# A change to a kernel

A Trainium2 kernel in raw Bass. Each change is traced through the code before it is run; then its result is given, and at the end why.

## The inputs

From the reference program:

~~~python
D_MODEL = 1024
BATCH = 1
SEQ = 256
DEPTH = 1
D_MIX = D_MODEL
LRU_WIDTH = D_MIX // 4
LRU_BLOCKS = 4
LRU_CONV = 4
LRU_C = 8.0
HG_HEADS = 4
HG_DK = 64
HG_DV = 64
HG_CHUNK = 64
ATT_HEADS = 8
ATT_HD = 64
MOBA_BLOCK = 256
MOBA_TOPK = 3
Q_BLOCK = 64
D_FF = 4 * D_MODEL
EPS = 1e-6
NEG = -1e30
TINY = 1e-30
SPLITS = (LRU_WIDTH, LRU_WIDTH,
          HG_HEADS * HG_DK, HG_HEADS * HG_DK, HG_HEADS * HG_DV, HG_HEADS * HG_DV,
          ATT_HEADS * ATT_HD, ATT_HEADS * ATT_HD, ATT_HEADS * ATT_HD)
D_IN = sum(SPLITS)
D_OUT_CAT = LRU_WIDTH + HG_HEADS * HG_DV + ATT_HEADS * ATT_HD
GLA_HEADS = 4
GLA_DK = 128
GLA_DV = 256
GLA_RANK = 16
GLA_TAU = 16.0
GLA_CHUNK = 64
GLA_QK = GLA_HEADS * GLA_DK
GLA_V = GLA_HEADS * GLA_DV
SGU_GROUPS = 8
SGU_CH = D_MODEL // SGU_GROUPS
SGU_W = SGU_GROUPS * SGU_CH
SGU_CHUNK = 128
PEER_HEADS = 8
PEER_NKEYS = 128
PEER_NEXP = PEER_NKEYS * PEER_NKEYS
PEER_DQ = 256
PEER_TOPK = 16
PEER_BLOCK = 128
IN_WIDTH = sum(IN_SIZES)
def setup_inputs(seed=0):
    out = dict(first_inputs(seed))
    for name, value in second_inputs(seed + 1).items():
        if name != "x":
            out[name + "_2"] = value
    return out
def setup_inputs(seed=0):
    import zlib
    import numpy as np
    out = dict(_drawn_inputs(seed))
    spreads = {}
    factors = {'lru_ba': 8.0,
     'lru_bx': 8.0,
     'hg_norm_w': 4.724,
     'lru_out_norm': 2.936,
     'b_ada_2': 4.011,
     'norm1_w_2': 8.0,
     'b_alpha_2': 8.0,
     'gla_norm_w_2': 8.0,
     'sgu_ln_w_2': 8.0,
     'sgu_ln_b_2': 8.0,
     'sgu_b_2': 8.0,
     'norm2_w_2': 8.0,
     'peer_w_q_2': 8.0,
     'peer_keys1_2': 8.0,
     'peer_keys2_2': 8.0,
     'peer_down_2': 8.0,
     'peer_up_2': 8.0,
     'final_norm_w_2': 2.818}
    for name, (base, spread) in spreads.items():
        noise = np.random.default_rng([zlib.crc32(name.encode()), seed]).standard_normal(out[name].shape)
        drawn = base * np.exp(spread * noise) if base else spread * noise
        out[name] = __import__('jax').numpy.asarray(drawn.astype(out[name].dtype))
    for name, factor in factors.items():
        out[name] = (out[name] * factor).astype(out[name].dtype)
    return out
~~~

## The kernel

This version passes the check below. Parts that the changes do not touch are left out, as marked.

~~~python
import concourse.bass as bass
from concourse import mybir
from concourse.alu_op_type import AluOpType as ALU
from contextlib import ExitStack
import numpy as np
F32 = mybir.dt.float32
F32R = mybir.dt.float32r
U32 = mybir.dt.uint32
BF16 = mybir.dt.bfloat16
ACT = mybir.ActivationFunctionType
AX = mybir.AxisListType
P = 128
D = 1024
T = 256
TT = T // P
KC = D // P
EPS = 1e-6
TINY = 1e-30
NEXP_ROWS = 128
R = 4
N_IN_F, N_IN_M, N_WOUT, N_FFN, N_IN2_F, N_IN2_M, N_WOUT2, N_WQ, N_PEER = 8, 8, 8, 32, 8, 48, 8, 16, NEXP_ROWS
# ... lines 22 to 25 left out
T_FFN = T_WOUT + N_WOUT
T_IN2_F = T_FFN + 2 * N_FFN
T_IN2_M = T_IN2_F + N_IN2_F
T_WOUT2 = T_IN2_M + N_IN2_M
# ... lines 30 to 33 left out
HALF = N_PEER // 2
N_ADA = 48
ADA_FIRST = 40
ADA_IN_FFN = 9
GROUPS = ["mix_T", "in_M", "y_T", "wout", "mlp_T", "ffn", "in2_T", "m_sv", "m_su", "m_v", "m_r",
# ... lines 39 to 42 left out
def acc_freed(group, bank):
    before = GROUPS[:GROUPS.index(group)]
    if not before or group == "peer":
        return None
    if group == "in_M":
        return (("turned_lo", turn("mix", 4, 1)), ("gy_done", 1), ("ri_done", 1), ("ld_done", 1))[bank]
    if group == "wout":
# ... lines 50 to 56 stand in the diff
        return (("turned_lo", turn("mlp", 4, 3)), ("turned_lo", turn("mlp", 4, 4)), ("x1_done", 2), ("x1_done", 4))[bank]
    if group == "merged_T":
# ... lines 59 to 64 left out
def acc_filled(group, bank):
    before = GROUPS[:GROUPS.index(group)]
# ... lines 67 to 79 left out
F_ORDER = [0, 1, 2, 3, 6, 7, 4, 5, 8, 12, 9, 13, 10, 14, 11, 15]
# ... lines 81 to 83 left out
IN2_BANKS = [0, 1, 4, 5]
# ... lines 85 to 92 left out
def turn(name, per, n):
    return per * TURNS.index(name) + n
# ... lines 95 to 105 left out
    def sync(self):
        self.eng.wait_ge(self.sem, self.n)
def build(nc, x, stream, ada, cols, rows, lru_w, hgmask, causal, alibi, iota, walr, wup, sguw, keys, out):
    ctx = ExitStack()
    with ctx:
# ... lines 111 to 113 left out
        def S(name):
            if name not in sems:
                sems[name] = ctx.enter_context(nc.semaphore(name))
            return sems[name]
# ... lines 118 to 120 left out
        xhl = sb("xhl", [P, 2, KC, T], F32R)
        xh, xl = xhl[:, 0], xhl[:, 1]
        ua = sb("ua", [P, 2, T])
        uh = sb("uh", [P, 2, T], F32R)
        ul = sb("ul", [P, 2, T], F32R)
# ... lines 126 to 130 left out
        arena = sb("arena", [P, 32768])
# ... lines 132 to 139 left out
        top = [0]
        def take(n, *dims):
            a = arena[:, top[0]:top[0] + n]
            top[0] += n
            assert top[0] <= 32768, top[0]
            if len(dims) == 2:
                a = a.rearrange("p (a b) -> p a b", a=dims[0])
            if len(dims) == 3:
                a = a.rearrange("p (a b c) -> p a b c", a=dims[0], b=dims[1])
            return a
        xn = take(2048, TT, D)
        xg = take(2048, KC, T)
        tmp = take(1024)
# ... lines 153 to 157 left out
        zF = take(4096, 16, T)
        zM = take(2048, TT, D)
        y = take(2048, TT, D)
        adar = take(4096, R, 1024)
# ... lines 162 to 166 left out
        hk, hq, hb, h1, h2 = (take(512, 2, T) for _ in range(5))
# ... lines 168 to 171 left out
        ali = take(384)
        xg_, xn_ = (t_.rearrange("p a b -> p (a b)") for t_ in (xg, xn))
        sc, pp = (xg_[:, n:n + 768].rearrange("p (a b) -> p a b", a=2) for n in (0, 768))
        mix_r = xn_[:, 1536:1792]
        pT = xn_[:, 0:768].rearrange("p (a b) -> p a b", a=2)
        sg = xg_[:, 1536:2048].rearrange("p (a b) -> p a b", a=2)
        nmx, psm, prs = take(16), take(16), take(16)
# ... lines 179 to 206 stand in the diff
        top[0] = shared
        pq = take(4096, 16, T)
        top[0] = 16384
# ... lines 210 to 228 left out
        units3 = arena[:, :].rearrange("p (n t) -> p n t", t=T)
        fin_t = arena[:, 2048:4096].rearrange("p (a d) -> p a d", a=TT)
        fin_g = arena[:, 4096:5120]
        fin_w = arena[:, 5120:6144]
# ... lines 233 to 238 stand in the diff
            return h1f if h == 1 else h2f[:, TOT_AT[h]:TOT_AT[h] + 512 // h]
        def c_(name, j=None, n=1):
# ... lines 241 to 245 left out
        SS = dict(mix=0, lru=1, att=2, mlp=3, fin=4, n1=5, sgm=6, sgv=7, n2=8, last=9, sgs=10, out=10)
        RS_AT = 12
        raw_full = [S(f"raw_full{s}") for s in range(R)]
        ada_full = [S(f"ada_full{s}") for s in range(R)]
        hi_done, lo_done, tile_used = S("hi_done"), S("lo_done"), S("tile_used")
        acc_ready = S("acc_ready")
        ada_used = S("ada_used")
        block = ctx.enter_context(nc.Block())
        @block.sync
        def _(sp):
# ... lines 256 to 269 left out
            sp.dma_start(tmp, rows[:, 0:D].to_broadcast([P, D])).then_inc(S("consts1_in"), 16)
            sp.dma_start(ali, alibi).then_inc(S("consts1_in"), 16)
            sp.dma_start(gate1, rows[:, 5 * D:6 * D].to_broadcast([P, D])).then_inc(S("gate1_b"), 16)
            def ada_tile(n, row=None, free=None):
                if free is None and n >= R:
                    free = n - R + 1
# ... lines 276 to 282 stand in the diff
                    ada_tile(n - T_IN_M)
                if n in range(T_WOUT, T_WOUT + R):
                    ada_tile(n - T_WOUT + R)
            for n in range(2 * R, 2 * R + 2):
                ada_tile(n)
# ... lines 288 to 303 left out
            sp.dma_start(wal.rearrange("p a b -> p (a b)"), walr).then_inc(S("consts2_in"), 16)
            sp.dma_start(wupt, wup).then_inc(S("consts2_in"), 16)
            sp.dma_start(rw.rearrange("p a b -> p (a b)"), rows[:, 2 * D:4 * D].to_broadcast([P, 2 * D]))\
                .then_inc(S("consts2_in"), 16)
# ... lines 308 to 323 stand in the diff
                    sp.wait_ge(S("ada_rows"), 2)
# ... lines 325 to 332 left out
            sp.wait_ge(S("turned_lo"), turn("wq", 4, 4))
# ... lines 334 to 355 left out
        def _(pool):
            def lo(slot, count):
                pool.wait_ge(hi_done, count)
                nc.gpsimd.tensor_tensor(wlo[:, slot, :], raw[:, slot, :], whi[:, slot, :].bitcast(F32),
                                        ALU.subtract).then_inc(lo_done, 1)
# ... lines 361 to 403 left out
            part = s_(SS["n2"])[:, 1:2]
# ... lines 405 to 414 left out
            for tt in range(TT):
                part, dst = s_(SS["last"])[:, tt:tt + 1], rs("out", tt)
# ... lines 417 to 424 left out
        def _(act):
# ... lines 426 to 430 left out
            def his(a, b):
                with act.Fori(0, (b - a) // R) as i:
                    for u in range(R):
                        hi((a + u) % R, i + (a + u) // R, i * R + (a + u + 1 - R))
                upper_of(b - (b - a) % R, b)
            def upper_of(a, b):
                for n in range(a, b):
                    hi(n % R, n // R, n + 1 - R)
# ... lines 439 to 495 left out
            act.wait_ge(S("in_f"), 4)
# ... lines 497 to 511 left out
            act.wait_ge(S("in_f"), 6)
            nc.scalar.activation(bank[7][:, :].rearrange("p (a b) -> p a b", a=2), zF[:, 6:8, :], ACT.Sigmoid)\
                .then_inc(S("f_sig"), 1)
            nc.scalar.activation(hk, zF[:, 6:8, :], ACT.Sigmoid, scale=-1.0).then_inc(S("k_sig"), 1)
            upper_of(R + 6, R + 8)
            act.wait_ge(S("in_f"), 8)
# ... lines 518 to 538 left out
            def head_exp(h):
                act.wait_ge(S("a_max"), h + 1)
                if h >= 2:
                    act.wait_ge(S("a_tr"), h - 1)
                for tt, (a, b) in enumerate(((0, 128), (128, 384))):
                    last = nc.scalar.activation(pp[:, h % 2, a:b], sc[:, h % 2, a:b], ACT.Exp,
                                                bias=nmx[:, 2 * h + tt:2 * h + tt + 1], scale=-1.0,
                                                accum_out=psm[:, 2 * h + tt:2 * h + tt + 1])
                last.then_inc(S("a_exp"), 1)
            def head_pT(h):
# ... lines 549 to 551 left out
                nc.scalar.activation(pT[:, h % 2, :], bank[3 if h < 6 else h - 2][:, 0:384], ACT.Copy).then_inc(S("a_pT"), 1)
            def y_upper(b):
                act.wait_ge(acc_ready, acc_filled("y_T", b))
                for j in range(2):
                    k = 2 * b + j
                    last = nc.scalar.activation(xh[:, k, :], bank[Y_BANKS[b]][:, j * T:(j + 1) * T], ACT.Copy,
                                                scale=c_("ygain", k))
# ... lines 559 to 582 stand in the diff
            upper_of(T_WOUT + 3, T_WOUT + 4)
            head_pT(5)
            head_exp(6)
            head_exp(7)
            head_pT(6)
            upper_of(T_WOUT + 4, T_WOUT + 5)
# ... lines 589 to 605 left out
            def unit(slot, used, n):
                act.wait_ge(tile_used, used)
                u_, w_ = bank[4 + slot][:, 0:T], bank[4 + slot][:, T:2 * T]
# ... lines 609 to 611 left out
                nc.scalar.activation(w_, u_, ACT.Square).then_inc(S("ffn_act"), 1)
# ... lines 613 to 643 left out
            def read_out(group, tiles_end, dst, func, sum_to=None):
                for b in range(4):
# ... lines 646 to 650 left out
                    last = nc.scalar.activation(dst[:, b // 2, (b % 2) * 512:(b % 2 + 1) * 512], bank[b][:, :],
                                                func, **extra)
# ... lines 653 to 661 stand in the diff
            his(T_IN2_M + 7, T_IN2_M + 8 + 3)
            read_out("m_sv", T_IN2_M + 8, msv, ACT.Gelu, st[:, 2 * SS["sgs"]:2 * SS["sgs"] + 4])
            upper_of(T_IN2_M + 11, T_IN2_M + 12)
            act.wait_ge(S("sg_mean"), 1)
            for tt in range(TT):
                nc.scalar.activation(xn[:, tt, :], msv[:, tt, :], ACT.Square, bias=s_(SS["sgm"])[:, tt:tt + 1],
# ... lines 668 to 670 left out
            for b in range(2):
                nc.scalar.activation(bank[6 + b][:, :], rw[:, 1, b * 512:(b + 1) * 512], ACT.Copy)\
                    .then_inc(S("rw_copied"), 1)
# ... lines 674 to 684 left out
            for p in range(2):
                nc.scalar.activation(heads(4 + p), t1[:, 2 * p:2 * p + 2, :], ACT.Ln, bias=1.0).then_inc(S("z_ln"), 1)
# ... lines 687 to 705 left out
            nc.scalar.activation(xn, mr, ACT.Sigmoid).then_inc(S("r_sig"), 1)
# ... lines 707 to 715 left out
            def merged_upper(b):
                tt, ks = b // 2, slice(4 * (b % 2), 4 * (b % 2) + 4)
                act.wait_ge(acc_ready, acc_filled("merged_T", b))
                nc.scalar.activation(xh[:, ks, tt * P:(tt + 1) * P], bank[4 + b][:, :].rearrange("p (a t) -> p a t", a=4),
                                     ACT.Copy).then_inc(S("turned_hi"), 1)
# ... lines 721 to 726 left out
            act.wait_ge(tile_used, T_IN2_M + 48)
# ... lines 728 to 751 left out
            def expert_units(c, i):
# ... lines 753 to 758 left out
                src = bank[(4 if c < HALF else 1) + c % 2][:, 0:T]
# ... lines 760 to 782 left out
            def expert_upper(c, i, ahead=True):
# ... lines 784 to 788 left out
                src = arena[:, c * T:(c + 1) * T] if i is None else arena[:, bass.ds(i * (R * T) + c * T, T)]
# ... lines 790 to 822 left out
        def _(pe):
# ... lines 824 to 870 left out
            def m_group(a, group, turned=None, before=lambda k: None, within={}):
                for k in range(KC):
                    before(k)
                    if turned and k % 2 == 0:
                        pe.wait_ge(S("turned_lo"), turn(turned, 4, k // 2 + 1))
                    def part(**kw):
                        m_tile((a + k) % R, a + k + 1, xh[:, k, :], xl[:, k, :], group if k == 0 else None,
                               final=(k == KC - 1), **kw)
                    if k in within:
                        part(banks=(0, 1), used=False)
                        within[k]()
                        part(banks=(2, 3))
                    else:
                        part()
# ... lines 885 to 952 left out
            def lru_gates():
                pe.wait_ge(S("consts1_in"), 64)
                pe.wait_ge(S("xc_done"), 1)
                for g in range(2):
                    for c in range(2):
                        for b in range(2):
                            ps = slice(64 * b, 64 * b + 64)
# ... lines 960 to 962 left out
            def level_scores(n):
                pe.wait_ge(S("h_qk"), n + 1)
                if n == 0:
                    pe.wait_ge(S("in_f"), N_IN_F)
# ... lines 967 to 980 left out
                for c in range(2):
                    for tt in range(TT):
                        dst, at = (2 * tt + c) * P, tt * P
                        for a in range(0, P, 2 * h):
                            ks = slice(at + a, at + a + h)
                            qs = ks if h == P else slice(at + a + h, at + a + 2 * h)
# ... lines 987 to 999 left out
            for n in range(N_IN_F):
                if n >= 2:
                    pe.wait_ge(S("in_f"), n - 1)
# ... lines 1003 to 1010 left out
            m_group(T_IN_M, "in_M",
                    before=lambda k: level_scores(k - 1) if k else None, within={KC - 1: lambda: level_scores(7)})
# ... lines 1013 to 1018 left out
            def ada_row(g):
# ... lines 1020 to 1035 stand in the diff
                    pe.wait_ge(S("a_pT"), h)
                for j in range(3):
# ... lines 1038 to 1055 left out
            def hg_values():
# ... lines 1057 to 1063 left out
                            last = nc.tensor.matmul(dst, attx[:, 2 * (h % 2) + h // 2, :], zM[:, 0, h * 64:(h + 1) * 64],
                                                    start=False, stop=True)
# ... lines 1066 to 1071 stand in the diff
                        last = nc.tensor.transpose(bank[Y_BANKS[b]][:, j * T + tt * P:j * T + (tt + 1) * P],
                                                   y[:, tt, k * P:(k + 1) * P], ident[:, :])
                last.then_inc(acc_ready, 1)
            def qk_tile(n):
                if n >= 2:
                    pe.wait_ge(S("in_f"), N_IN_F + n - 1)
# ... lines 1078 to 1080 left out
            qk_tile(0)
# ... lines 1082 to 1117 stand in the diff
                    a_turn(6)
                    a_turn(7)
# ... lines 1120 to 1170 left out
            for n in range(2):
                f_tile_wide((T_IN2_F + n) % R, T_IN2_F + n + 1, bank[2 + n][:, :], None if n else "in2")
            ada_columns(7)
            for n in range(2, N_IN2_F):
                pe.wait_ge(S("qk_out"), n - 1)
                f_tile_wide((T_IN2_F + n) % R, T_IN2_F + n + 1, bank[2 + n % 2][:, :])
# ... lines 1177 to 1194 stand in the diff
            def sgu_products(k):
                if k != 2:
# ... lines 1197 to 1199 left out
                pe.wait_ge(S("g_qk"), 4)
                for tt in range(TT):
                    for g in range(8):
                        last = nc.tensor.matmul(bank[4 + 2 * tt + g // 4][:, (g % 4) * P:(g % 4 + 1) * P], sgw[:, g, :],
                                                msv[:, tt, g * P:(g + 1) * P], start=True, stop=True)
                        if g % 4 == 3:
                            last.then_inc(S("sgu_mm"), 1)
            m_group(T_IN2_M + 24, "m_r", before=sgu_products)
            pe.wait_ge(S("sgu_done"), 4)
# ... lines 1209 to 1219 left out
            for tt in range(TT):
                for h in range(4):
                    if tt and h == 2:
                        pe.wait_ge(ada_used, N_ADA)
# ... lines 1224 to 1243 left out
            def wout2_part(k, banks):
                pe.wait_ge(S("turned_lo"), turn("merged", 4, 2 * (banks[-1] // 2) + k // 4 + 1))
# ... lines 1246 to 1357 left out
        def _(v):
            own = Steps(v, S("dve_steps"))
            tst, tsc, ttt, stt = nc.vector.tensor_tensor, nc.vector.tensor_scalar, nc.vector.tensor_tensor, \
# ... lines 1361 to 1364 left out
            def turned(name, gains, first=0, banks=range(4), at=range(8)):
                for b in banks:
                    v.wait_ge(S("turned_hi"), turn(name, 4, b + 1))
# ... lines 1368 to 1375 left out
                    last.then_inc(S("turned_lo"), 1)
            def turned_shifted(group, name, gains, shifts, at):
                for b in (0, 2):
                    v.wait_ge(acc_ready, acc_filled(group, b))
                    for j in range(2):
                        k = 2 * b + j
                        src = bank[at[b]][:, j * T:(j + 1) * T]
# ... lines 1383 to 1385 left out
            def turned_among(name, gains, banks):
                for b in banks:
                    v.wait_ge(S("turned_hi"), turn(name, 4, b + 1))
                    for j in range(2):
                        k = 2 * b + j
                        last = stt(xl[:, k, :], bank[T_BANKS[b]][:, j * T:(j + 1) * T], gains[:, k:k + 1],
                                   xh[:, k, :].bitcast(F32), ALU.mult, ALU.subtract)
                    last.then_inc(S("turned_lo"), 1)
# ... lines 1394 to 1401 stand in the diff
                    v.wait_ge(S("ada_cols"), g - 7)
                for j in range(2):
                    k = 2 * m + j
                    src = w_[:, j * 512:(j + 1) * 512]
                    if k == 0:
                        ins = tsc(acc_, src, sil[:, 0:1], None, ALU.mult)
                    else:
                        ins = stt(ada_sum(g) if k == KC - 1 else acc_, src, sil[:, k:k + 1], acc_, ALU.mult, ALU.add)
                    if j:
                        ins.then_inc(ada_used, 1)
                    else:
                        own(ins)
                        own.sync()
# ... lines 1415 to 1426 left out
            stt(tiny[:, 0:2], c_("lam"), -1.0, c_("lam"), ALU.mult, ALU.max).then_inc(S("lam_abs"), 1)
# ... lines 1428 to 1430 left out
            def in_f(n):
                v.wait_ge(tile_used, n + 1 if n < N_IN_F else T_IN_QK + n - N_IN_F + 1)
                k = F_ORDER[n]
                d_, src = zF[:, k, :], bank[4 + n % 2][:, 0:T]
                stt(d_, src, 0.125 if k in (8, 9, 10, 11) else 1.0, mix_r, ALU.mult, ALU.mult)\
                    .then_inc(S("in_f"), 1)
            def chunks(a, n, dst, done):
                with v.Fori(0, n // 2) as i:
                    for u in range(2):
                        v.wait_ge(tile_used, i * 2 + (a + u + 1))
                        d_ = dst[:, bass.ds(i * 2 + u, 1), :]
                        src = bank[4 + u][:, :].rearrange("p (a b t) -> p a t b", a=1, b=2)
                        nc.vector.tensor_reduce(d_, src, AX.X, ALU.add).then_inc(done, 1)
# ... lines 1444 to 1449 left out
            def two(t_):
                return t_[:, :].rearrange("p (a b) -> p a b", a=2)
# ... lines 1452 to 1458 left out
            def totals(h):
                even_odd = lambda t_: t_.rearrange("p (a two) -> p a two", two=2)
                src, copy_ = even_odd(tot(h)), even_odd(tot_copy(h))
# ... lines 1462 to 1473 left out
            v.wait_ge(S("in_f"), 2)
# ... lines 1475 to 1492 left out
            ttt(two(bank[1]), two(bank[1]), zF[:, 2:4, :], ALU.mult).then_inc(S("gy_arg"), 1)
# ... lines 1494 to 1497 left out
            ttt(ld, two(bank[3]), xc, ALU.mult).then_inc(S("ld_done"), 1)
# ... lines 1499 to 1504 left out
            ttt(gy, two(bank[1]), zF[:, 2:4, :], ALU.mult).then_inc(S("gy_done"), 1)
# ... lines 1506 to 1510 left out
            ttt(hq, two(bank[6]), zF[:, 4:6, :], ALU.mult).then_inc(S("h_qk"), 1)
# ... lines 1512 to 1514 left out
            def level_acc(n):
                for odd in range(2):
# ... lines 1517 to 1519 left out
                    src = bank[4 + odd][:, :].rearrange("p (a b) -> p a b", a=4)
                    dst = att[:, 4 * odd:4 * odd + 4, :]
                    mk = msk[:, min(n, 5):min(n, 5) + 1, :].bitcast(U32).to_broadcast([P, 4, P])
                    if n:
                        nc.vector.copy_predicated(dst, mk, src).then_inc(S("h_acc"), 1)
# ... lines 1525 to 1560 left out
            stt(lc, two(bank[0]), 1.0, lc, ALU.add, ALU.mult).then_inc(S("lru_m2"), 1)
# ... lines 1562 to 1565 left out
                    .then_inc(S("h_acc"), 1)
            def a_soft(h):
# ... lines 1568 to 1574 stand in the diff
                    last = nc.vector.tensor_reduce(nmx[:, 2 * h + tt:2 * h + tt + 1], sc[:, h % 2, a:b], AX.X, ALU.min)
                last.then_inc(S("a_max"), 1)
            def y_lower(b):
                v.wait_ge(S("turned_hi"), turn("y", 4, b + 1))
                for j in range(2):
                    k = 2 * b + j
                    last = stt(xl[:, k, :], bank[Y_BANKS[b]][:, j * T:(j + 1) * T], c_("ygain", k),
                               xh[:, k, :].bitcast(F32), ALU.mult, ALU.subtract)
                last.then_inc(S("turned_lo"), 1)
# ... lines 1584 to 1610 stand in the diff
                yv = y[:, tt, 256:512].rearrange("p (h e) -> p h e", h=4)
# ... lines 1612 to 1623 stand in the diff
            a_soft(6)
            a_soft(7)
# ... lines 1626 to 1674 left out
            def x2_add(tt):
                for b in (2 * tt, 2 * tt + 1):
                    filled("ffn", b, T_IN2_F)
                    stt(x_half(b), bank[b][:, :], rs("mlp", tt), x_half(b), ALU.mult, ALU.add).then_inc(S("x2_done"), 1)
# ... lines 1679 to 1703 left out
            stt(gain[:, 0:8], mod[:, 8:16], 1.0, c_("n1"), ALU.add, ALU.mult).then_inc(S("gain_set"), 1)
# ... lines 1705 to 1707 left out
            def fin_scale(tt):
                stt(xres[:, tt, :], xres[:, tt, :], rs("fin", tt), tmp, ALU.mult, ALU.mult).then_inc(S("fin_done"), 1)
            def in2_f(n):
                v.wait_ge(tile_used, T_IN2_F + n + 1)
                nc.vector.tensor_reduce(qk[:, n, :], bank[2 + n % 2][:, :].rearrange("p (a t) -> p t a", a=2), AX.X,
                                        ALU.add).then_inc(S("qk_out"), 1)
# ... lines 1714 to 1716 left out
                in2_f(n)
# ... lines 1718 to 1727 stand in the diff
                gate_row(g, gate1, "gate1_b").then_inc(S("gate1_done"), 1)
# ... lines 1729 to 1737 stand in the diff
                    filled(group, b, tiles_end)
                    nc.vector.tensor_copy(dst[:, b // 2, (b % 2) * 512:(b % 2 + 1) * 512], bank[b][:, :])\
# ... lines 1740 to 1749 left out
            stt(t1, t2, -1.0, t2, ALU.mult, ALU.max).then_inc(S("z_abs"), 1)
            v.wait_ge(S("sg_mean"), 1)
            for tt in range(TT):
                v.wait_ge(S("squares"), squared("sgv", tt + 1))
                for b in range(2):
                    cs = slice(b * 512, (b + 1) * 512)
                    v.wait_ge(S("rw_copied"), b + 1)
# ... lines 1757 to 1760 left out
            for tt in range(TT):
                for b in range(2):
                    cs = slice(b * 512, (b + 1) * 512)
                    v.wait_ge(S("rw_copied"), b + 3)
# ... lines 1765 to 1791 left out
            for p in range(2):
                v.wait_ge(S("g_dec"), p + 3)
                ttt(t3[:, 2 * p:2 * p + 2, :], heads(6 + p), qk[:, 4 + 2 * p:6 + 2 * p, :], ALU.mult)\
                    .then_inc(S("g_qk"), 1)
# ... lines 1796 to 1801 left out
            ttt(t1[:, :, 0:P], bank[6][:, :].rearrange("p (a t) -> p a t", a=4), qk[:, 4:8, 0:P], ALU.mult)\
                .then_inc(S("g_qk"), 1)
            v.wait_ge(S("g_dec"), 7)
            stt(t1[:, :, P:T], bank[7][:, :].rearrange("p (a t) -> p a t", a=4), 128 ** -0.5, qk[:, 0:4, P:T],
                ALU.mult, ALU.mult).then_inc(S("g_qk"), 1)
            for tt in range(TT):
                for g in range(8):
                    if g % 4 == 0:
                        v.wait_ge(S("sgu_mm"), 2 * tt + g // 4 + 1)
                    cs = slice(g * P, (g + 1) * P)
                    last = stt(msu[:, tt, cs], bank[4 + 2 * tt + g // 4][:, (g % 4) * P:(g % 4 + 1) * P],
# ... lines 1813 to 1818 stand in the diff
                ttt(AT[:, 4 * tt:4 * tt + 4, :], bank[4 + tt][:, :].rearrange("p (a b) -> p a b", a=4),
# ... lines 1820 to 1823 left out
            v.wait_ge(S("r_sig"), 1)
# ... lines 1825 to 1831 stand in the diff
            v.wait_ge(S("roots"), rooted("gla"))
            for tt in range(TT):
                for h in range(4):
                    n = 4 * tt + h
                    last = stt(go[:, tt, h * T:(h + 1) * T], bank[4 + 2 * tt + h // 2][:, (h % 2) * T:(h % 2 + 1) * T],
# ... lines 1837 to 1839 left out
            v.wait_ge(S("sgu_done"), 4)
# ... lines 1841 to 1845 left out
            def merged_lower(b):
                tt, ks = b // 2, slice(4 * (b % 2), 4 * (b % 2) + 4)
                at = slice(tt * P, (tt + 1) * P)
                v.wait_ge(S("turned_hi"), turn("merged", 4, b + 1))
                ttt(xl[:, ks, at], bank[4 + b][:, :].rearrange("p (a t) -> p a t", a=4), xh[:, ks, at].bitcast(F32),
                    ALU.subtract).then_inc(S("turned_lo"), 1)
# ... lines 1852 to 1916 left out
            for tt in range(TT):
                ls = slice(8 * tt, 8 * tt + 8)
                e4 = eqs.rearrange("p (l k) n -> p l k n", l=8)
                for l in range(0, 8, 2):
                    hits = [bank[j][:, 0:8 * NPAIR].rearrange("p (k n) -> p k n", n=NPAIR) for j in range(4)]
                    for j in range(4):
                        ks = slice(8 * (j % 2), 8 * (j % 2) + 8)
# ... lines 1924 to 1926 left out
                    for j in range(4):
                        ks = slice(8 * (j % 2), 8 * (j % 2) + 8)
# ... lines 1929 to 2058 left out
def kernel(**inputs):
# ... lines 2060 to 2064 left out
    q2, k2, v2, r2, alr, su, sv, ga, gb = (w_in2[:, at[j]:at[j + 1]] for j in range(9))
    in_f = list(f_tiles(np.concatenate([w_in[:, 0:1024], w_in[:, 1536:2560]], 1))[F_ORDER])
# ... lines 2067 to 2099 left out
    arrays = {
        "x": a["x"][0].reshape(TT, P, D).transpose(1, 0, 2).reshape(P, TT * D),
        "stream": np.stack(tiles).reshape(T_END * P, D),
        "ada": w_ada,
        "cols": cols, "rows": rows, "lru_w": np.concatenate(lru, 1),
        "hgmask": np.concatenate(masks, 1).astype(np.uint32),
        "causal": (s <= t).astype(np.float32),
# ... lines 2107 to 2113 stand in the diff
    nc = bacc.Bacc("TRN2", target_bir_lowering=False, num_devices=1)
    args = {}
    for name, v_ in arrays.items():
        arrays[name] = v_ = np.ascontiguousarray(v_)
# ... lines 2118 to 2122 left out
~~~

## The check

Each version is built for the chip and then run in the instruction-level simulator with its race detector on. The run must end, and the outputs must be finite and agree with the reference within bounds. A version can fail by a data race, a semaphore race, a deadlock, NaN or inf, wrong values, a read of memory that it has not written, or a refusal by the build. The simulator fills memory that was never written with NaN and refuses most reads of bytes that still belong to an earlier tile.

## Change 1, to the kernel above

~~~diff
--- before.py
+++ after.py
@@ -50,7 +50,7 @@
         return (("turned_lo", turn("y", 4, 1)), ("turned_lo", turn("y", 4, 2)), ("a_raw", 6), ("a_pT", 6))[bank]
     last = before[-1]
     if last == "in2_T":
-        return (("xg_out", 1), ("xg_out", 2), ("qk_out", 7), ("qk_out", 8))[bank]
+        return (("turned_lo", turn("in2", 4, 1)), ("turned_lo", turn("in2", 4, 2)), ("qk_out", 7), ("qk_out", 8))[bank]
     if group == "mlp_T":
         return (("turned_lo", turn("y", 4, 3)), ("turned_lo", turn("y", 4, 4)), ("x1_done", 1), ("x1_done", 3))[bank]
     if group == "ffn":
@@ -179,28 +179,31 @@
         hss, hrs = take(8), take(8)
         top[0] = shared
         qk = take(2048, 8, T)
-        mv, mr, mga, msu = (take(2048, TT, D) for _ in range(4))
-        late_ada = top[0]
-        take(2048)
-        msv = take(2048, TT, D)
+        mv, mr, mga = (take(2048, TT, D) for _ in range(3))
+        spare = take(2048)
+        msu, msv = (take(2048, TT, D) for _ in range(2))
         t1, t2, t3, tG = (take(1024, 4, T) for _ in range(4))
-        adar2 = arena[:, late_ada:late_ada + 4096].rearrange("p (r n) -> p r n", r=R)
         def ada_sum(g):
             if g in (0, 1, 8, 9):
                 return gate2[:, (g % 2) * 512:(g % 2 + 1) * 512]
             if g >= 10:
-                return tmp[:, (g % 2) * 512:(g % 2 + 1) * 512]
+                return tG.rearrange("p a b -> p (a b)")[:, (g % 2) * 512:(g % 2 + 1) * 512]
             return ada_late[:, (g - 2) * 512:(g - 1) * 512]
         hkf, hqf, h1f, h2f = (t_.rearrange("p a b -> p (a b)") for t_ in (hk, hq, h1, h2))
         AT = take(1536, 12, P)
         go = take(2048, TT, D)
         rw = take(2048, 2, D)
         gla_w = tmp
+        late_ada = [b_[:, j * 1024:(j + 1) * 1024]
+                    for b_ in (spare, rw.rearrange("p a b -> p (a b)"), qk.rearrange("p a b -> p (a b)"),
+                               msv.rearrange("p a b -> p (a b)")) for j in range(2)]
         sgw = take(1024, 8, P)
         caus = take(128)
         wal = take(128, KC, 16)
-        wupt = t1.rearrange("p a b -> p (a b)")[0:16, 0:512]
-        alT = t1.rearrange("p a b -> p (a b)")[0:16, 512:768]
+        wupt = t1.rearrange("p a b -> p (a b)")[0:96, 0:512]
+        wup_hl = uh[0:96, :, :].rearrange("p a t -> p (a t)")
+        al_hl = ul[0:96, 0, :]
+        wal_hl = ul[:, 1, :].rearrange("p (k n) -> p k n", k=KC)
         gss, grs = take(8), take(8)
         gain = take(16)
         g_at = take(16, 8, 2)
@@ -233,6 +236,8 @@
         fin_o = arena[:, 6144:8192].rearrange("p (a d) -> p a d", a=TT)
         last_sq = arena[:, 8192:10240].rearrange("p (a d) -> p a d", a=TT)
         bank = [ctx.enter_context(nc.psum_tensor(f"bank{i}", [P, 512], F32)) for i in range(8)]
+        def score_bank(h):
+            return bank[1 + h % 2 if h < 6 else h - 2]
         def tot(h):
             return bank[7][:, :] if h == 1 else bank[6][:, TOT_AT[h]:TOT_AT[h] + 512 // h]
         def tot_copy(h):
@@ -276,7 +281,10 @@
                 if free is not None:
                     sp.wait_ge(ada_used, free)
                 src = ada[n * P:(n + 1) * P, :] if row is None else ada[bass.ds(row, P), :]
-                sp.dma_start((adar if n < ADA_FIRST else adar2)[:, n % R, :], src).then_inc(ada_full[n % R], 16)
+                sp.dma_start(adar[:, n % R, :], src).then_inc(ada_full[n % R], 16)
+            def late_ada_tile(j):
+                n = ADA_FIRST + j
+                sp.dma_start(late_ada[j], ada[n * P:(n + 1) * P, :]).then_inc(ada_full[j // 2], 16)
             for n in range(R, T_FFN):
                 tile(n % R, n * P, n - R + 1)
                 if n in range(T_IN_M, T_IN_M + R):
@@ -308,16 +316,22 @@
             sp.dma_start(sgw.rearrange("p a b -> p (a b)"), sguw).then_inc(S("consts2_in"), 16)
             sp.dma_start(gla_w, rows[:, D:2 * D].to_broadcast([P, D])).then_inc(S("consts2_in"), 16)
             sp.dma_start(caus, causal).then_inc(S("consts2_in"), 16)
-            with sp.Fori(0, 9) as i:
+            with sp.Fori(0, 6) as i:
                 for u in range(R):
                     tile(u, i * (R * P) + (T_IN2_M + u) * P, i * R + (T_IN2_M - R + u + 1))
-            sp.wait_ge(S("sgu_mm"), 4)
-            for n in range(ADA_FIRST, ADA_FIRST + R):
-                ada_tile(n)
-            for n in range(T_IN2_M + 36, T_WOUT2 + 8):
+            sp.wait_ge(S("rw_copied"), 4)
+            for j in range(4):
+                late_ada_tile(j)
+            for n in range(T_IN2_M + 24, T_WOUT2 + 8):
                 tile(n % R, n * P, n - R + 1)
-                if n in range(T_IN2_M + 41, T_IN2_M + 45):
-                    ada_tile(ADA_FIRST + R + n - T_IN2_M - 41)
+                if n == T_IN2_M + 31:
+                    sp.wait_ge(S("g_qk"), 4)
+                    late_ada_tile(4)
+                    late_ada_tile(5)
+                if n == T_IN2_M + 35:
+                    sp.wait_ge(S("sgu_mm"), 4)
+                    late_ada_tile(6)
+                    late_ada_tile(7)
             for n in range(T_WQ, T_WQ + 8):
                 tile(n % R, n * P, n - R + 1)
                 if n == T_WQ + 2:
@@ -559,24 +573,24 @@
                 last.then_inc(S("turned_hi"), 1)
             upper_of(T_IN_QK + 5, T_IN_QK + 6)
             head_exp(0)
+            head_exp(1)
             upper_of(T_IN_QK + 6, T_IN_QK + 7)
-            head_exp(1)
             head_pT(0)
             upper_of(T_IN_QK + 7, T_WOUT)
             head_pT(1)
             head_exp(2)
+            head_exp(3)
             upper_of(T_WOUT, T_WOUT + 1)
             head_pT(2)
             act.wait_ge(S("lru_tr"), 1)
             for tt in range(TT):
                 sums(bank[0][:, tt * T:(tt + 1) * T], tt, 256, hb, s_(SS["lru"]), S("squares"))
-            head_exp(3)
             upper_of(T_WOUT + 1, T_WOUT + 2)
             head_pT(3)
             head_exp(4)
+            head_exp(5)
             upper_of(T_WOUT + 2, T_WOUT + 3)
             head_pT(4)
-            head_exp(5)
             act.wait_ge(tile_used, T_WOUT)
             y_upper(0)
             y_upper(1)
@@ -653,9 +667,13 @@
                     last.then_inc(S(READ_OUT[group]), 1)
             for n in range(T_IN2_F + R, T_IN2_F + R + 3):
                 hi(n % R, n // R, n + 1 - R)
-            his(T_IN2_F + R + 3, T_IN2_M + 7)
-            act.wait_ge(S("xg_out"), 4)
+            upper_of(T_IN2_F + R + 3, T_IN2_M + 3)
             act.wait_ge(S("consts2_in"), 96)
+            nc.scalar.activation(wal_hl[:, :, 0:16], wal, ACT.Copy)\
+                .then_inc(S("rank_hi"), 1)
+            nc.scalar.activation(wup_hl, wupt, ACT.Copy).then_inc(S("rank_hi"), 1)
+            upper_of(T_IN2_M + 3, T_IN2_M + 7)
+            act.wait_ge(S("turned_lo"), turn("in2", 4, 4))
             for b in range(2):
                 nc.scalar.activation(bank[4 + b][:, :], rw[:, 0, b * 512:(b + 1) * 512], ACT.Copy)\
                     .then_inc(S("rw_copied"), 1)
@@ -1020,16 +1038,22 @@
                 pe.wait_ge(ada_used, 4 * (g - g % 2 + 2))
                 nc.tensor.matmul(bank[6 + g % 2][:, :], one.to_broadcast([P, P]), ada_sum(g), start=True, stop=True)\
                     .then_inc(S("ada_rows"), 1)
-            def a_scores(h):
-                ps = slice(64 * (h % 2), 64 * (h % 2) + 64)
-                pe.wait_ge(S("in_f"), N_IN_F + 4 * (h // 2 // 2) + 2 * (h // 2 % 2) + 2)
-                if h and h < 6:
-                    pe.wait_ge(S("a_raw"), h)
-                q_, k_ = zF[ps, 8 + h // 2, :], zF[ps, 12 + h // 2, :]
-                dst = bank[2 if h < 6 else h - 2]
-                nc.tensor.matmul(dst[:, 0:128], q_[:, 0:P], k_[:, 0:P], start=True, stop=True)
-                nc.tensor.matmul(dst[:, 128:384], q_[:, P:T], k_, start=True, stop=True)\
-                    .then_inc(S("a_sc"), 1)
+            def score_pair(h):
+                for n in (h, h + 1):
+                    pe.wait_ge(S("in_f"), N_IN_F + 4 * (h // 2 // 2) + 2 * (h // 2 % 2) + 2)
+                    if 2 <= n < 6:
+                        pe.wait_ge(S("a_raw"), n - 1)
+                if h == 2:
+                    pe.wait_ge(S("hg_read"), 1)
+                qs, ks = zF[:, 8 + h // 2, :], zF[:, 12 + h // 2, :]
+                for part in range(2):
+                    for n in (h, h + 1):
+                        ps = slice(64 * (n % 2), 64 * (n % 2) + 64)
+                        if part == 0:
+                            nc.tensor.matmul(score_bank(n)[:, 0:128], qs[ps, 0:P], ks[ps, 0:P], start=True, stop=True)
+                        else:
+                            nc.tensor.matmul(score_bank(n)[:, 128:384], qs[ps, P:T], ks[ps, :], start=True, stop=True)\
+                                .then_inc(S("a_sc"), 1)
             def a_turn(h):
                 pe.wait_ge(S("a_exp"), h + 1)
                 if h:
@@ -1066,6 +1090,8 @@
                 last.then_inc(S("h_o"), 1)
             def y_turn(b):
                 pe.wait_ge(S("y_ready"), 2 if b < 2 else 4)
+                if b == 1:
+                    pe.wait_ge(S("a_raw"), 5)
                 for j in range(2):
                     k = 2 * b + j
                     for tt in range(TT):
@@ -1082,36 +1108,33 @@
             level_scores(8)
             qk_tile(1)
             pe.wait_ge(S("in_m"), 4)
-            a_scores(0)
+            score_pair(0)
             qk_tile(2)
-            a_scores(1)
+            pe.wait_ge(S("a_raw"), 1)
             hg_values()
             a_turn(0)
             qk_tile(3)
             a_turn(1)
-            a_scores(2)
             pe.wait_ge(S("lru_h"), 1)
             a_values(0)
+            score_pair(2)
             qk_tile(4)
             a_turn(2)
-            a_scores(3)
             lru_turn()
             a_values(1)
             qk_tile(5)
             a_turn(3)
-            a_scores(4)
             a_values(2)
+            score_pair(4)
             qk_tile(6)
             a_turn(4)
-            a_scores(5)
             a_values(3)
             y_turn(0)
             y_turn(1)
             qk_tile(7)
             a_turn(5)
             a_values(4)
-            a_scores(6)
-            a_scores(7)
+            score_pair(6)
             def late_heads(k):
                 if k == 1:
                     a_values(5)
@@ -1177,18 +1200,21 @@
                 if n == 3:
                     pe.wait_ge(S("mod_done"), 2)
                     ada_row(9)
-            pe.wait_ge(S("gate1_done"), 2)
-            pe.wait_ge(S("xg_out"), 4)
-            pe.wait_ge(S("consts2_in"), 96)
-            for k in range(KC):
-                last = nc.tensor.matmul(bank[6][0:16, 0:T], wal[:, k, :], xg[:, k, :], start=(k == 0),
-                                        stop=(k == KC - 1))
-            last.then_inc(S("alr"), 1)
-            m_group(T_IN2_M, "m_sv")
+            def low_rank(n):
+                if n != 2:
+                    return
+                pe.wait_ge(S("gate1_done"), 2)
+                pe.wait_ge(S("rank_lo"), 1)
+                for k in range(KC):
+                    last = nc.tensor.matmul(bank[6][0:32, :], wal_hl[:, k, :],
+                                            xhl[:, :, k, :], start=(k == 0), stop=(k == KC - 1))
+                last.then_inc(S("alr"), 1)
+            m_group(T_IN2_M, "m_sv", before=low_rank)
+            pe.wait_ge(S("rank_lo"), 2)
             pe.wait_ge(S("alr_out"), 1)
             for h in range(4):
-                last = nc.tensor.matmul(bank[6 + h // 2][:, (h % 2) * T:(h % 2 + 1) * T], wupt[:, h * P:(h + 1) * P],
-                                        alT, start=True, stop=True)
+                last = nc.tensor.matmul(bank[6 + h // 2][:, (h % 2) * T:(h % 2 + 1) * T], wup_hl[:, h * P:(h + 1) * P],
+                                        al_hl, start=True, stop=True)
             last.then_inc(S("z_mm"), 1)
             m_group(T_IN2_M + 8, "m_su")
             m_group(T_IN2_M + 16, "m_v")
@@ -1394,8 +1420,12 @@
             def ada_tile(n):
                 g, m = n // 4, n % 4
                 acc_ = bank[6 if R <= n < ADA_FIRST else 7][:, :]
-                w_ = (adar if n < ADA_FIRST else adar2)[:, n % R, :]
-                v.wait_ge(ada_full[n % R], 16 * (n // R + 1))
+                if n < ADA_FIRST:
+                    w_ = adar[:, n % R, :]
+                    v.wait_ge(ada_full[n % R], 16 * (n // R + 1))
+                else:
+                    w_ = late_ada[n - ADA_FIRST]
+                    v.wait_ge(ada_full[(n - ADA_FIRST) // 2], 16 * (ADA_FIRST // R) + 32)
                 if n:
                     v.wait_ge(ada_used, n)
                 if g in (8, 9) and m == 3:
@@ -1568,7 +1598,7 @@
                 v.wait_ge(S("a_sc"), h + 1)
                 if h >= 2:
                     v.wait_ge(S("a_exp"), h - 1)
-                stt(sc[:, h % 2, :], ali, -2.0 ** -(h + 1), bank[2 if h < 6 else h - 2][:, 0:384], ALU.mult, ALU.subtract)\
+                stt(sc[:, h % 2, :], ali, -2.0 ** -(h + 1), score_bank(h)[:, 0:384], ALU.mult, ALU.subtract)\
                     .then_inc(S("a_raw"), 1)
                 v.wait_ge(S("a_raw"), h + 1)
                 for tt, (a, b) in enumerate(((0, 128), (128, 384))):
@@ -1584,27 +1614,28 @@
             yg = y[:, :, 256:512]
             in_f(9)
             a_soft(0)
-            in_f(10)
+            a_soft(1)
             v.wait_ge(S("lru_sqrt"), 1)
             own(ttt(two(bank[6]), two(bank[0]), ld, ALU.mult)); own.sync()
             for c in range(2):
                 cs = slice(c * T, (c + 1) * T)
                 own(nc.vector.tensor_tensor_scan(bank[0][:, cs], lb_[:, c, :], bank[6][:, cs], 0.0, ALU.mult, ALU.add))
-            a_soft(1)
-            in_f(11)
+            in_f(10)
             own.sync()
             ttt(xc, two(bank[0]), gy, ALU.mult).then_inc(S("lru_h"), 1)
             v.wait_ge(S("h_o"), 1)
             own(nc.vector.tensor_copy(yg, two(bank[1]))); own.sync()
-            own(ttt(h2, two(bank[1]), yg, ALU.mult)); own.sync()
+            ttt(h2, two(bank[1]), yg, ALU.mult).then_inc(S("hg_read"), 1)
+            v.wait_ge(S("hg_read"), 1)
             nc.vector.tensor_reduce(hss, h2.rearrange("p a (h e) -> p (a h) e", h=4), AX.X, ALU.add)\
                 .then_inc(S("hg_ss"), 1)
+            in_f(11)
             a_soft(2)
+            a_soft(3)
             in_f(12)
             v.wait_ge(S("sg_tanh"), 1)
             own(stt(sg, sg, 1.0, zM[:, :, 256:512], ALU.add, ALU.mult)); own.sync()
             own(stt(yg, yg, 0.5, sg, ALU.mult, ALU.mult)); own.sync()
-            a_soft(3)
             in_f(13)
             v.wait_ge(S("roots"), rooted("hg"))
             for tt in range(TT):
@@ -1612,12 +1643,12 @@
                 last = ttt(yv, yv, hrs[:, 4 * tt:4 * tt + 4].unsqueeze(2).to_broadcast([P, 4, 64]), ALU.mult)
             last.then_inc(S("y_ready"), 1)
             a_soft(4)
+            a_soft(5)
             v.wait_ge(S("roots"), rooted("lru"))
             for tt in range(TT):
                 last = tsc(y[:, tt, 0:256], bank[0][:, tt * T:(tt + 1) * T], rs("lru", tt), None, ALU.mult)
             last.then_inc(S("y_ready"), 1)
             in_f(14)
-            a_soft(5)
             in_f(15)
             y_lower(0)
             y_lower(1)
@@ -1718,10 +1749,6 @@
             v.wait_ge(S("ada_cols"), 8)
             ttt(mod[:, 16:32], bank[7][:, 16:32], c_("bada")[:, 16:32], ALU.add).then_inc(S("mod_done"), 1)
             v.wait_ge(S("mod_done"), 2)
-            for b in range(4):
-                nc.vector.tensor_copy(xg[:, 2 * b:2 * b + 2, :],
-                                      bank[IN2_BANKS[b]][:, :].rearrange("p (a t) -> p a t", a=2))\
-                    .then_inc(S("xg_out"), 1)
             for n in range(2, 4):
                 in2_f(n)
             for g in (8, 9):
@@ -1729,9 +1756,19 @@
             stt(gain[:, 8:16], mod[:, 24:32], 1.0, c_("n2"), ALU.add, ALU.mult).then_inc(S("gain_set"), 1)
             for n in range(4, N_IN2_F):
                 in2_f(n)
+            v.wait_ge(S("consts2_in"), 96)
+            v.wait_ge(S("rank_hi"), 2)
+            ttt(wal_hl[:, :, 16:32], wal, wal_hl[:, :, 0:16].bitcast(F32), ALU.subtract).then_inc(S("rank_lo"), 1)
+            ttt(wup_hl[32:64, :], wupt[32:64, :], wup_hl[32:64, :].bitcast(F32), ALU.subtract).then_inc(S("rank_lo"), 1)
             v.wait_ge(S("alr"), 1)
-            nc.vector.tensor_copy(alT, bank[6][0:16, 0:T]).then_inc(S("alr_out"), 1)
-            v.wait_ge(S("consts2_in"), 96)
+            al = bank[7][0:32, 0:T]
+            own(nc.vector.tensor_reduce(al, bank[6][0:32, :].rearrange("p (a t) -> p t a", a=2), AX.X, ALU.add))
+            own.sync()
+            for g in range(2):
+                own(nc.vector.tensor_copy(al_hl[32 * g:32 * g + 32, :], al))
+            own.sync()
+            ttt(al_hl[64:96, :], al, al_hl[0:32, :].bitcast(F32), ALU.subtract)\
+                .then_inc(S("alr_out"), 1)
             ttt(sgw, sgw, caus.unsqueeze(1).to_broadcast([P, 8, P]), ALU.mult).then_inc(S("sgw_masked"), 1)
             def read_out(group, tiles_end, dst, done):
                 for b in range(4):
@@ -1813,6 +1850,9 @@
                                c_("sgb", g), msu[:, tt, cs], ALU.add, ALU.mult)
                     if g % 4 == 3:
                         last.then_inc(S("sgu_done"), 1)
+            v.wait_ge(S("sgu_done"), 4)
+            for n in range(ADA_FIRST, ADA_FIRST + 6):
+                ada_tile(n)
             read_out("m_r", T_IN2_M + 32, mr, "r_out")
             for tt in range(TT):
                 v.wait_ge(S("g_sc"), tt + 1)
@@ -1825,7 +1865,7 @@
             ttt(mr, mr, xn, ALU.mult).then_inc(S("r_gated"), 1)
             v.wait_ge(S("r_gated"), 1)
             own(ttt(mr, mr, gla_w.unsqueeze(1).to_broadcast([P, TT, D]), ALU.mult)); own.sync()
-            for n in range(ADA_FIRST, N_ADA):
+            for n in range(ADA_FIRST + 6, N_ADA):
                 ada_tile(n)
             v.wait_ge(S("ga_out"), 4)
             own(ttt(mr, mr, mga, ALU.mult)); own.sync()
@@ -2107,7 +2147,7 @@
         "alibi": np.concatenate(rel, 1).astype(np.float32),
         "iota": np.concatenate([np.broadcast_to(t, (P, P)), np.eye(P)], 1).astype(np.float32),
         "walr": alr.reshape(KC, P, 16).transpose(1, 0, 2).reshape(P, P),
-        "wup": a["w_alpha_up_2"][0],
+        "wup": np.concatenate([a["w_alpha_up_2"][0]] * 6),
         "sguw": a["sgu_w_2"][0].transpose(2, 0, 1).reshape(P, D),
         "keys": np.concatenate([a["peer_keys1_2"][0].T, a["peer_keys2_2"][0].T], 1),
     }
~~~

### Trace

1. Hunks in order.
- `acc_freed`, case `in2_T`: banks 0 and 1 wait on `turned_lo` instead of `xg_out`.
- Arena: `msu` moves up one slot and `spare` takes its place. `adar2` goes; `late_ada` is eight 1024-wide pieces in spare, rw, qk and msv. `ada_sum(10/11)` moves to `tG`. `wupt` grows to 96 rows; `wup_hl`, `al_hl` and `wal_hl` live in `uh`/`ul`.
- `score_bank`: banks 1/2, then 4/5.
- SP: late tiles wait on `rw_copied`, `g_qk`, `sgu_mm`.
- ACT: `head_exp` reordered, `rank_hi` added.
- PE: `score_pair`, `y_turn` wait, `low_rank`, 96-row z product.
- DVE: late tile waits, `a_soft` in pairs, `hg_read`, `xg` copies removed, `rank_lo`, split `al`, six late ada tiles moved earlier.
- Host: `wup` repeated six times.

2. Freed banks. `IN2_BANKS` is [0, 1, 4, 5], so m_sv takes banks 0 and 1 after turns 1 and 2 of in2, and 2 and 3 after `qk_out` 7 and 8. Banks 4 and 5 receive the rw copies on ACT, which now waits for `turn("in2", 4, 4)`. With the `xg` copies gone, the lower-half read is the last printed reader of each. Closed.

3. Arena arithmetic. Old: qk, four 2048 blocks, 2048, msv. New: qk, three blocks, spare, msu, msv. Both are 14336 floats, so `msv`, `t1` and everything after keep their addresses. No growth.

4. Are the late pieces free when loaded? j=0..3 land in `spare` (no other named use) and `rw`. The copies of `rw[:, 0]` bring `rw_copied` to 2 and those of `rw[:, 1]` to 4; SP waits for 4. j=4,5 fill all 2048 floats of `qk`. The last printed reads of qk are the two t1 products, and the PE's own `g_qk` 4 wait guards its overwrite of bank 7, which the last of them reads; so 4 is the final one. j=6,7 fill `msv` after `sgu_mm` 4, its matmul reads. Closed by those waits.

5. Late semaphores. Slots 0..3 received ten early tiles each: 160. Pieces 2k and 2k+1 use semaphore k, ending at 192; DVE waits 16*10+32 = 192 for either. The Trainium skill warns that two DMAs sharing a semaphore can satisfy a partial count; here only the full sum is awaited. Sound.

6. Can SP stall the stream? `Fori(0, 6)` gives tiles +0..+23, then `rw_copied` 4. ACT reaches that copy after `upper_of(T_IN2_M + 11, T_IN2_M + 12)`, so tile +24 is not needed. Tile +31 itself waits for use of +28. Tile +35 waits for +32 in `lo_done`, past the sgu matmuls. DVE, stopped on pieces 4 and 5 before `read_out("m_r")`, likely needs only +28 used, and m_r fills banks 0-3 without that read. No cycle.

7. Bank 7 during late ada. DVE starts after `sgu_done` 4, its last sgu read of bank 7. PE's go products enter bank 7 at tt=1, h=2, behind `ada_used` N_ADA. `AT` holds 12 blocks of 128, three banks' worth, from bank 4. Guarded.

8. Does `tG` still hold anything? Tile 43 writes its first half before m_r is read out. ACT's decays are complete at `g_dec` 7, awaited before `g_qk` 4. The printed products go to t3 and t1; the left-out one before them has an unseen destination. The move away from `tmp` is needed, since `gla_w` is read afterwards. The printed lines show no conflict.

9. Score banks. Heads 0, 2, 4 use bank 1; 1, 3, 5 bank 2; 6, 7 banks 4, 5. Pair 0 follows `in_m` 4, freeing banks 0-3. `hg_values` writes bank 1 after `a_raw` 1. Pair 2 needs `a_raw` 1 and 2 plus `hg_read` 1; the increment sits on the second DVE read of bank 1, after the first was synchronised. Pair 4 needs `a_raw` 3 and 4. Is y turn 1 in bank 1 safe? It waits `a_raw` 5, head 4's read. Wout bank 2 waits `a_raw` 6, head 5's. The two row tiles, partitions 0-63 and 64-127, always hit different banks, so the skill's row-tile collision rule for PSUM is respected.

10. Deadlock walk. Pair 0 needs `in_f` 10, given by `in_f(9)` before `a_soft(0)`. Softs 0 and 1 give a_max 2, ACT does exp 0 and 1, then hi of +6 needs qk_tile(2), which is issued before any a_turn. PE does hg_values, turn 0, qk_tile(3), turn 1 with `a_pT` 1. `in_f(10)` needs qk_tile(2), then `lru_h`; `in_f(11)` needs qk_tile(3), issued. Pair 2 needs `in_f` 12: met. Softs 2, 3; exp 2 and 3 need `a_tr` 1 and 2: met. hi of T_WOUT needs qk_tile(4), before turn 2. Turn 3 has `a_exp` 4 and `a_pT` 3. Pair 4 needs `in_f` 14: `in_f(13)` needs qk_tile(5), issued. Exp 5 needs `a_tr` 4, done by turn 3. Pair 6 needs `in_f` 16; tile 7 precedes it. No cycle.

11. Low rank. `wal_hl` is 8 x 32 = 256 floats, equal to `ul[:, 1, :]`; `wup_hl` is 512. ACT writes them after hi of T_IN2_M+2, which waits for use of T_IN2_M-1, past the FFN matmuls. DVE subtracts after `rank_hi` 2. PE output is [32, 512] in bank 6, one bank, with hi and lo halves summed by the reduce into bank 7, whose gate row was read by `gate1_done` 2. Rows 0-15 carry the high weights, 16-31 the low.

12. Upper product. Rows 0-31: al hi by w hi; 32-63: al hi by w lo; 64-95: al lo by w hi. Six copies of 16 rows make 96, so every row is written, and each group sums both al parts. Starts 0, 32, 64 are quadrant bounds; the final subtract has both inputs at partition 0. `rank_lo` 2 and `alr_out` 1 precede the z matmul and its overwrite of banks 6 and 7. `alr_out` follows the last al write. Values agree with the unsplit product.

13. Weighing. No printed step yields a fault. The riskiest accesses are pair 2 in bank 1, closed by `pe.wait_ge(S("hg_read"), 1)`, and the early `tG` write, closed for the printed readers by `g_dec` 7 and `sgu_done` 4, with an unseen product left as residual doubt. The forecast is that the version passes.

Verdict before the run: it passes the check (chance of passing: 75 in 100).

### Result

The version passed the check. It also gave the right result on a Trainium2 chip.

## Why change 1 passed

A near version failed with a data race:

~~~text
RaceCondition: Single-core race (core 0)
WRITE(bank7) without proper synchronization with prior op READ(bank7) which is DVE instruction #393, but this WRITE is only synchronized with DVE instructions through #380.
Prior Instruction I-7049 : DVE TensorScalarPtr wait:S[sgu_mm]>=4 out=[dt.float32@arena_set+19072:[[32768, 128], [1, 128]]] in=[dt.float32@bank7_set:[[512, 128], [1, 128]], dt.float32@col_set+104:[[108, 128], [1, 1]], dt.float32@arena_set+19072:[[32768, 128], [1, 128]]] op0=AluOpType.add reverse0=False op1=AluOpType.mult reverse1=False apply_transpose=False is_tensor_scalar_addr=False is_scalar_tensor_tensor=True is_tensor_tensor_scan=False negate_second_output=False 
[cut]
~~~

From that version to this one:

~~~diff
--- before.py
+++ after.py
@@ -1851,4 +1851,5 @@
                     if g % 4 == 3:
                         last.then_inc(S("sgu_done"), 1)
+            v.wait_ge(S("sgu_done"), 4)
             for n in range(ADA_FIRST, ADA_FIRST + 6):
                 ada_tile(n)
~~~

The easiest place to break is the early late-ada group. `acc_ = bank[6 if R <= n < ADA_FIRST else 7][:, :]` puts tile 40's sum in bank 7, and its k=0 `tsc` overwrites that bank. Just before it, the same DVE reads `bank[4 + 2 * tt + g // 4]`, which is bank 7 for tt=1, g=4 to 7.

The near version differs only by lacking `v.wait_ge(S("sgu_done"), 4)`. Its message names the prior read: the `msu` op waiting `S[sgu_mm]>=4` and reading `bank7_set` 128 wide, which is tt=1, g=4. The write is known only to follow DVE work through #380, while the read is #393. The writer is not named; likely it is tile 40's first op. Its own waits, `ada_full[0]` at 192 and `ada_used` at 40, do not cover that read.

The fourth `sgu_done` increment sits on tt=1, g=7, behind g=4 in the in-order DVE queue, so the added wait covers all four reads. The deciding rule comes from the message together with the added DVE wait: a DVE write after a DVE read of the same PSUM bytes needs a completion wait or an explicit drain. Before the change, the late tiles came after `read_out("m_r")` and several other waits. The near version on a chip: not run.

The trace in hindsight. Step 7 decided it: "DVE starts after `sgu_done` 4, its last sgu read of bank 7." That is the line the near version lacks. Step 13 named `hg_read` and `tG` as the riskiest accesses instead.

Read as tile indices, four numbers are one too high. Step 6: "Tile +31 itself waits for use of +28"; the load waits for `lo_done`, which ends at the lower half of tile +27, not for a use by PE, and the same holds for "needs only +28 used" later in that step. Step 6: "Tile +35 waits for +32"; the last is +31. Step 11: "waits for use of T_IN2_M-1"; the last is T_IN2_M-2. The conclusions stand: ACT's decays for `g_qk` 4 come before hi of +27, and hi of +31 waits for use of +27, while k=2 of m_r is tile +26.

Step 4 (last qk reader), step 7 (`AT` banks) and step 8 (unseen product) rest partly on left-out lines; the pass shows no fault there.

To carry over. When a block of DVE work is moved earlier, list the PSUM banks it writes and check that a completion wait or an explicit drain covers the DVE's own last reads of them; waits on the block's loads and on its own earlier steps need not.
